# Last feed-forward layer: side work keyed by preparation index, with one pass over all steps

A Trainium2 kernel in Tile, reviewed for correctness before it was run.

## The reference

~~~python
import jax, jax.numpy as jnp
from jax import lax
import numpy as np
D_MODEL = 2048
BATCH = 1
SEQ = 256
DEPTH = 1
CHUNK = 64
D_MIX = D_MODEL
D_MLSTM = D_MIX // 2
MLSTM_HEADS = 4
MLSTM_HEAD_DIM = D_MLSTM // MLSTM_HEADS
D_RGLRU = D_MIX - D_MLSTM
RG_BLOCKS = 8
RG_BLOCK_DIM = D_RGLRU // RG_BLOCKS
CONV_WIDTH = 4
RG_C = 8.0
D_FF = 5632
FFN_WEIGHT = 0.5
ALPHA = float((2 * DEPTH) ** 0.25)
BETA = float((8 * DEPTH) ** -0.25)
LN_EPS = 1e-5
N_SUBLAYERS = 3
IN_COLS = 4 * D_MLSTM + 2 * MLSTM_HEADS + 2 * D_RGLRU
kernel_name = "hybrid_mlstm_rglru_macaron_block"
def _layer_norm(x, gain=None, bias=None):
    xf = x.astype(jnp.float32)
    mu = xf.mean(-1, keepdims=True)
    var = jnp.square(xf - mu).mean(-1, keepdims=True)
    y = (xf - mu) * lax.rsqrt(var + LN_EPS)
    if gain is not None:
        y = y * gain.astype(jnp.float32) + bias.astype(jnp.float32)
    return y.astype(x.dtype)
def _swiglu(u, w13, w2):
    g, v = jnp.split(u @ w13, 2, axis=-1)
    return (jax.nn.silu(g) * v) @ w2
def _mlstm(q, k, v, i_pre, f_pre):
    B, S, H, Dh = q.shape
    nc = S // CHUNK
    def to_chunks(t):
        t = t.astype(jnp.float32).reshape((B, nc, CHUNK, H) + t.shape[3:])
        return jnp.moveaxis(jnp.moveaxis(t, 1, 0), 3, 2)
    qc = to_chunks(q)
    kc = to_chunks(k) * (Dh ** -0.5)
    vc = to_chunks(v)
    li = to_chunks(i_pre)
    lf = to_chunks(jax.nn.log_sigmoid(f_pre.astype(jnp.float32)))
    tri = jnp.tril(jnp.ones((CHUNK, CHUNK), dtype=bool))
    def step(carry, xs):
        C, n, m = carry
        qb, kb, vb, lib, lfb = xs
        b = jnp.cumsum(lfb, axis=-1)
        d = b[..., :, None] - b[..., None, :] + lib[..., None, :]
        d = jnp.where(tri, d, -jnp.inf)
        inter = b + m[..., None]
        m_t = jnp.maximum(inter, d.max(-1))
        w_intra = jnp.exp(d - m_t[..., None])
        w_inter = jnp.exp(inter - m_t)
        s = jnp.einsum('bhtd,bhsd->bhts', qb, kb) * w_intra
        num = (w_inter[..., None] * jnp.einsum('bhtd,bhde->bhte', qb, C)
               + jnp.einsum('bhts,bhse->bhte', s, vb))
        den = w_inter * jnp.einsum('bhtd,bhd->bht', qb, n) + s.sum(-1)
        h = num / jnp.maximum(jnp.abs(den), jnp.exp(-m_t))[..., None]
        b_last = b[..., -1]
        w_log = b_last[..., None] - b + lib
        m_new = jnp.maximum(b_last + m, w_log.max(-1))
        decay = jnp.exp(b_last + m - m_new)
        w_s = jnp.exp(w_log - m_new[..., None])
        C = decay[..., None, None] * C + jnp.einsum('bhs,bhsd,bhse->bhde', w_s, kb, vb)
        n = decay[..., None] * n + jnp.einsum('bhs,bhsd->bhd', w_s, kb)
        return (C, n, m_new), h
    init = (jnp.zeros((B, H, Dh, Dh), jnp.float32),
            jnp.zeros((B, H, Dh), jnp.float32),
            jnp.zeros((B, H), jnp.float32))
    _, hs = lax.scan(step, init, (qc, kc, vc, li, lf))
    hs = jnp.transpose(hs, (1, 0, 3, 2, 4)).reshape(B, S, H, Dh)
    return hs.astype(v.dtype)
def _causal_depthwise_conv(x, w, b):
    S = x.shape[1]
    xp = jnp.pad(x, ((0, 0), (CONV_WIDTH - 1, 0), (0, 0)))
    y = b
    for tap in range(CONV_WIDTH):
        y = y + xp[:, tap:tap + S] * w[tap]
    return y
def _rg_lru(x, wa, ba, wx, bx, lam):
    B, S, C = x.shape
    xb = x.reshape(B, S, RG_BLOCKS, RG_BLOCK_DIM)
    r = jax.nn.sigmoid(jnp.einsum('bsnd,nde->bsne', xb, wa).reshape(B, S, C) + ba)
    i = jax.nn.sigmoid(jnp.einsum('bsnd,nde->bsne', xb, wx).reshape(B, S, C) + bx)
    log_a = -RG_C * r.astype(jnp.float32) * jax.nn.softplus(-lam.astype(jnp.float32))
    a = jnp.exp(log_a)
    u = jnp.sqrt(-jnp.expm1(2.0 * log_a)) * (i * x).astype(jnp.float32)
    def combine(left, right):
        a1, b1 = left
        a2, b2 = right
        return a1 * a2, a2 * b1 + b2
    _, h = lax.associative_scan(combine, (a, u), axis=1)
    return h.astype(x.dtype)
def setup_inputs(seed: int = 0) -> dict:
    key = jax.random.key(seed)
    ks = jax.random.split(key, 24)
    nrm = jax.random.normal
    f32 = jnp.float32
    x = nrm(ks[0], (BATCH, SEQ, D_MODEL), f32)
    c = nrm(ks[1], (BATCH, D_MODEL), f32)
    w_ada = nrm(ks[2], (DEPTH, D_MODEL, N_SUBLAYERS * 3 * D_MODEL), f32) * D_MODEL ** -0.5
    b_ada = 0.01 * nrm(ks[3], (DEPTH, N_SUBLAYERS * 3 * D_MODEL), f32)
    ffn1_w13 = nrm(ks[4], (DEPTH, D_MODEL, 2 * D_FF), f32) * D_MODEL ** -0.5
    ffn1_w2 = nrm(ks[5], (DEPTH, D_FF, D_MODEL), f32) * (D_FF ** -0.5 * BETA)
    w_in = nrm(ks[6], (DEPTH, D_MODEL, IN_COLS), f32) * D_MODEL ** -0.5
    f_start = 4 * D_MLSTM + MLSTM_HEADS
    b_in = 0.01 * nrm(ks[7], (DEPTH, IN_COLS), f32)
    b_in = b_in.at[:, f_start:f_start + MLSTM_HEADS].add(
        jnp.linspace(3.0, 6.0, MLSTM_HEADS, dtype=f32))
    mlstm_norm_g = 1.0 + 0.02 * nrm(ks[8], (DEPTH, MLSTM_HEADS, MLSTM_HEAD_DIM), f32)
    rg_conv_w = nrm(ks[9], (DEPTH, CONV_WIDTH, D_RGLRU), f32) * CONV_WIDTH ** -0.5
    rg_conv_b = 0.01 * nrm(ks[10], (DEPTH, D_RGLRU), f32)
    rg_wa = nrm(ks[11], (DEPTH, RG_BLOCKS, RG_BLOCK_DIM, RG_BLOCK_DIM), f32) * RG_BLOCK_DIM ** -0.5
    rg_ba = 0.01 * nrm(ks[12], (DEPTH, D_RGLRU), f32)
    rg_wx = nrm(ks[13], (DEPTH, RG_BLOCKS, RG_BLOCK_DIM, RG_BLOCK_DIM), f32) * RG_BLOCK_DIM ** -0.5
    rg_bx = 0.01 * nrm(ks[14], (DEPTH, D_RGLRU), f32)
    a_pow = jax.random.uniform(ks[15], (DEPTH, D_RGLRU), f32, 0.9, 0.999)
    p = a_pow ** (1.0 / RG_C)
    rg_lambda = jnp.log(p) - jnp.log1p(-p)
    w_out = nrm(ks[16], (DEPTH, D_MIX, D_MODEL), f32) * (D_MIX ** -0.5 * BETA)
    ffn2_w13 = nrm(ks[17], (DEPTH, D_MODEL, 2 * D_FF), f32) * D_MODEL ** -0.5
    ffn2_w2 = nrm(ks[18], (DEPTH, D_FF, D_MODEL), f32) * (D_FF ** -0.5 * BETA)
    ln_g = 1.0 + 0.02 * nrm(ks[19], (DEPTH, N_SUBLAYERS, D_MODEL), f32)
    ln_b = 0.01 * nrm(ks[20], (DEPTH, N_SUBLAYERS, D_MODEL), f32)
    return {"x": x, "c": c, "w_ada": w_ada, "b_ada": b_ada,
            "ffn1_w13": ffn1_w13, "ffn1_w2": ffn1_w2,
            "w_in": w_in, "b_in": b_in, "mlstm_norm_g": mlstm_norm_g,
            "rg_conv_w": rg_conv_w, "rg_conv_b": rg_conv_b,
            "rg_wa": rg_wa, "rg_ba": rg_ba, "rg_wx": rg_wx, "rg_bx": rg_bx,
            "rg_lambda": rg_lambda, "w_out": w_out,
            "ffn2_w13": ffn2_w13, "ffn2_w2": ffn2_w2,
            "ln_g": ln_g, "ln_b": ln_b}
def reference(x, c, w_ada, b_ada, ffn1_w13, ffn1_w2, w_in, b_in, mlstm_norm_g,
              rg_conv_w, rg_conv_b, rg_wa, rg_ba, rg_wx, rg_bx, rg_lambda, w_out,
              ffn2_w13, ffn2_w2, ln_g, ln_b):
    B, S, _ = x.shape
    H, Dh = MLSTM_HEADS, MLSTM_HEAD_DIM
    for l in range(DEPTH):
        mod = (jax.nn.silu(c) @ w_ada[l] + b_ada[l]).reshape(B, N_SUBLAYERS, 3, D_MODEL)
        shift, scale, gate = mod[:, :, 0], mod[:, :, 1], mod[:, :, 2]
        def modulate(h, s):
            return _layer_norm(h) * (1.0 + scale[:, s, None, :]) + shift[:, s, None, :]
        y = _swiglu(modulate(x, 0), ffn1_w13[l], ffn1_w2[l])
        x = _layer_norm(ALPHA * x + FFN_WEIGHT * gate[:, 0, None, :] * y, ln_g[l, 0], ln_b[l, 0])
        u = modulate(x, 1)
        proj = u @ w_in[l] + b_in[l]
        q, k, v, o, i_pre, f_pre, x_rg, g_rg = jnp.split(
            proj, [D_MLSTM, 2 * D_MLSTM, 3 * D_MLSTM, 4 * D_MLSTM,
                   4 * D_MLSTM + H, 4 * D_MLSTM + 2 * H,
                   4 * D_MLSTM + 2 * H + D_RGLRU], axis=-1)
        h_m = _mlstm(q.reshape(B, S, H, Dh), k.reshape(B, S, H, Dh),
                     v.reshape(B, S, H, Dh), i_pre, f_pre)
        h_m = (_layer_norm(h_m) * mlstm_norm_g[l]).reshape(B, S, D_MLSTM) * jax.nn.sigmoid(o)
        x_rg = _causal_depthwise_conv(x_rg, rg_conv_w[l], rg_conv_b[l])
        h_r = _rg_lru(x_rg, rg_wa[l], rg_ba[l], rg_wx[l], rg_bx[l], rg_lambda[l])
        h_r = h_r * jax.nn.gelu(g_rg)
        y = jnp.concatenate([h_m, h_r], axis=-1) @ w_out[l]
        x = _layer_norm(ALPHA * x + gate[:, 1, None, :] * y, ln_g[l, 1], ln_b[l, 1])
        y = _swiglu(modulate(x, 2), ffn2_w13[l], ffn2_w2[l])
        x = _layer_norm(ALPHA * x + FFN_WEIGHT * gate[:, 2, None, :] * y, ln_g[l, 2], ln_b[l, 2])
    return x
_drawn_inputs = setup_inputs
def setup_inputs(seed=0):
    import zlib
    import numpy as np
    out = dict(_drawn_inputs(seed))
    spreads = {}
    factors = {'b_ada': 4.294,
     'mlstm_norm_g': 8.0,
     'rg_conv_b': 8.0,
     'rg_ba': 8.0,
     'rg_bx': 8.0,
     'ln_b': 2.912}
    for name, (base, spread) in spreads.items():
        noise = np.random.default_rng([zlib.crc32(name.encode()), seed]).standard_normal(out[name].shape)
        drawn = base * np.exp(spread * noise) if base else spread * noise
        out[name] = __import__('jax').numpy.asarray(drawn.astype(out[name].dtype))
    for name, factor in factors.items():
        out[name] = (out[name] * factor).astype(out[name].dtype)
    return out
~~~

## The kernel before

This version passed the check below.

Parts that the change does not touch are left out, as marked.

~~~python
from contextlib import ExitStack, contextmanager
from itertools import chain
import numpy as np
import concourse.bass as bass
import concourse.tile as tile
from concourse import mybir
from concourse._compat import with_exitstack
from concourse.masks import make_identity
F32 = mybir.dt.float32
F32R = mybir.dt.float32r
AF = mybir.ActivationFunctionType
ALU = mybir.AluOpType
P = 128
D = 2048
S = 256
KT = D // P
NT = S // P
DFF = 5632
NFF = DFF // P
H = 4
DH = 256
CW = 4
RG_C = 8.0
ALPHA = float(2.0 ** 0.25)
EPS = 1e-5
GRP = 8
STAGES = (3, 4, 4, 5)
RAMP = 24
KEPT = 3
EARLY = ((0, 0), (0, 1), (1, 0), (1, 1))
RAMP_RATE = (1.0, 0.8, 1.0, 0.6)
FFN1_RATE = 0.88
MIX_RATE = 0.5
SLOT = 2176
DOUBLE = ()
BY_DMA = ()
AHEAD = 3
# ... lines 38 to 49 left out
def block_kernel(ctx: ExitStack, tc: tile.TileContext, a: dict, out: bass.AP):
    nc = tc.nc
    cst = ctx.enter_context(tc.tile_pool(name="cst", bufs=1))
    big = ctx.enter_context(tc.tile_pool(name="big", bufs=1))
    wp = ctx.enter_context(tc.tile_pool(name="wp", bufs=1))
    psp = ctx.enter_context(tc.tile_pool(name="psp", bufs=8, space=bass.MemoryType.PSUM))
    sm = ctx.enter_context(tc.tile_pool(name="sm", bufs=4))
    ph = ctx.enter_context(tc.tile_pool(name="ph", bufs=1))
    def slot(name, dtype=F32):
        return ph.tile([P, SLOT], dtype, tag="slot", bufs=6, name=name)
    def spare():
        return [slot(w, F32R)[:, 0:2048] for w in ("sh", "sl")]
    def bank(name):
        return psp.tile([P, 512], F32, tag="ps", name=name)
# ... lines 64 to 66 left out
    def raw_tile(name):
# ... lines 68 to 70 left out
        return wp.tile([P, 2048], F32, tag="raw", bufs=4, name=name)
# ... lines 72 to 79 left out
    def split(tile, act, low):
        raw, name, into = tile
        hi, lo = into() if into else [wp.tile([P, 2048], F32R, tag=w, bufs=3, name=w[0] + name) for w in ("hi", "lo")]
# ... lines 83 to 105 left out
    V, A, G, T, Q = (Pinned(e) for e in (nc.vector, nc.scalar, nc.gpsimd, nc.tensor, nc.sync))
# ... lines 107 to 114 left out
    ident = cst.tile([P, P], F32, name="ident")
    make_identity(nc, ident)
    mhalf = cst.tile([P, 1], F32, name="mhalf")
# ... lines 118 to 124 left out
    def row_tile(name):
        return big.tile([P, D], F32, tag="row", bufs=2, name=name)
    scb = row_tile("scb")
    sc = cst.tile([P, KT], F32, name="sc")
# ... lines 129 to 134 left out
    def tokens(name):
        return big.tile([P, NT, D], F32, tag="x", name=name)
    x = Held(tokens("x0"))
    u2 = big.tile([P, KT, 2, S], F32R, name="u2")
    uh, ul = u2[:, :, 0, :], u2[:, :, 1, :]
    badac = cst.tile([P, 3, 3, KT], F32, name="badac")
    adac = cst.tile([P, 3, 3, KT], F32, name="adac")
    modc = adac[:, :, 0:2, :]
    gate = Held(row_tile("gate0"))
    dr = ctx.enter_context(tc.tile_pool(name="dr", bufs=1, space=bass.MemoryType.DRAM))
    rowd = dr.tile([KT, P], F32, name="rowd")
    xd = dr.tile([P, NT, D], F32, name="xd")
# ... lines 147 to 166 left out
    def gate_rows(s, weight):
        ps = bank(f"adag{s}")
        nc.tensor.transpose(ps[0:KT, 0:P], adac[:, s, 2, :], ident)
        row = sm.tile([KT, P], F32, tag="grow", bufs=1, name=f"grow{s}")
# ... lines 171 to 175 left out
    def rstd_of(var, name):
        v = sm.tile([P, 1], F32, tag="ve", name="ve" + name)
        nc.gpsimd.tensor_scalar_add(v, var, EPS)
        r = sm.tile([P, 1], F32, tag="rs", name="rs" + name)
        nc.gpsimd.tensor_tensor(r, v, mhalf, op=ALU.pow)
        return r
    def modulate(s, ns, k0, k, act=nc.scalar, vec=nc.vector, kept=None):
        for kt in range(k0, k0 + k, 2):
# ... lines 184 to 189 left out
            u = sm.tile([P, 2, S], F32, tag="u", bufs=2, name=f"u{s}_{kt}")
# ... lines 191 to 214 left out
    def mov_t(ps, hl, acth, actl, k0, t, first, last, pe=nc.tensor, **kw):
# ... lines 216 to 223 left out
        return end
    def mov_u(ps, hl, k, t, first, last, between=lambda: None, both=True):
        hi, lo = hl
        tk = slice(t * P, (t + 1) * P)
# ... lines 228 to 240 left out
    def mov_w(pss, hl, acth, actl, k0, first, last, pe=nc.tensor):
        for t in range(NT):
            end = mov_t(pss[t], hl, acth, actl, k0, t, first, last, pe)
        return end
    def half(t):
        return lambda: [u[:, :, t * P:(t + 1) * P] for u in (uh, ul)]
    def rows(k):
        return lambda: [u2[:, i:i + 4].rearrange("p a w b -> p (a w b)") for i in (k, k + 4)]
    def residual(s, t, n, y, sts, add=None):
        c = slice(n * 512, (n + 1) * 512)
        g = sm.tile([P, 512], F32, tag="gy", bufs=2, name=f"gy{s}{t}{n}")
# ... lines 252 to 258 left out
    def rstd_in_order(var, nm, sign=1.0):
        v = sm.tile([P, 1], F32, tag="ve", name="ve" + nm)
        G.tensor_scalar(v, var, sign, EPS, op0=ALU.mult, op1=ALU.add)
        r = sm.tile([P, 1], F32, tag="rs", name="rs" + nm)
        G.tensor_tensor(r, v, mhalf, op=ALU.pow)
        return r
    def boundary(s, ps, hls, order, mm, sts, following, gated=False):
# ... lines 266 to 271 left out
        if following:
            late = [k for k in range(4) if k not in ready]
            fw.update((k, load(tiles[k], f"{nm}{k}")) for k in late)
            sbt = sm.tile([P, 2], F32, tag="sb", bufs=1, name=f"sb{s}")
# ... lines 276 to 282 left out
        def take(t, n):
            gy = ps[t, n]
            if not gated:
                gy = sm.tile([P, 512], F32, tag="gy", bufs=2, name=f"gy{s}{t}{n}")
# ... lines 287 to 292 left out
        def norm(t, early={}):
            mv = sm.tile([P, 2], F32, tag="mv", name=f"mvp{s}{t}")
            V.bn_aggr(mv, sts[t].rearrange("p a b -> p (a b)"))
            r = rstd_in_order(mv[:, 1:2], f"p{s}{t}")
            sq = sums[t] = sm.tile([P, 2, 4], F32, tag="sq", bufs=2, name=f"sq{s}{t}")
            if early:
                nm_ = sm.tile([P, 2], F32, tag="nb", name=f"nbn{s}{t}")
                A.mul(nm_[:, 0:1], mv[:, 0:1], -1.0)
                diag = sm.tile([P, 512], F32, tag="gy", bufs=2, name=f"dm{s}{t}")[:, 0:P]
# ... lines 302 to 309 left out
            for n in sorted(range(4), key=lambda n: n in early):
                c = cs[n]
                if following:
                    V.scalar_tensor_tensor(x[:, t, c], x[:, t, c], r, b[:, c], op0=ALU.mult, op1=ALU.add,
                                           accum_out=sq[:, 0, n:n + 1])
                    junk = sm.tile([P, 512], F32, tag="gy" if t else "u", bufs=2, name=f"junk{s}{t}{n}")
# ... lines 316 to 321 left out
            if following:
                tot = tots[t] = sm.tile([P, 4], F32, tag="tot", bufs=2, name=f"tot{s}{t}")
# ... lines 324 to 328 left out
                nm_ = sm.tile([P, 2], F32, tag="nb", name=f"nbn{s}{t}")
# ... lines 330 to 344 left out
        def u_of(t, pt, k, u=None, js=range(4)):
            if u is None:
                u = sm.tile([P, 4, P], F32, tag="u", bufs=2, name=f"u{s}{t}_{k}")
# ... lines 348 to 362 left out
        def place(name):
            return [wp.tile([P, 2048], F32R, tag=w, bufs=3, name=w[0] + name) for w in ("hi", "lo")]
# ... lines 365 to 372 left out
        def takes(t, ns):
            for n in ns:
                yield from take(t, n)
        def run(steps, m=100):
            for _ in range(m):
                if next(steps, steps) is steps:
# ... lines 379 to 433 left out
        us[0] = sm.tile([P, 4, P], F32, tag="u", bufs=2, name=f"u{s}0_0")
# ... lines 435 to 463 left out
        whole += [(nps, raws[k], k, j, k == fill[0] and j == 0, False) for k in fill for j in range(4)]
        for i, (ps, raw, k, j, first, last) in enumerate(whole):
            if has_time and i == turn_at:
                for n in ready:
                    mov_low(ps0, fw[n], n, 0)
            for n in {turn_at: (0,), turn_at + 1: (1, 3)}.get(i, ()):
                turn(1, n1, n)
            whole_t(ps, raw, un[k], j, first, last)
# ... lines 472 to 474 left out
        u_high(1, us[0], 0)
        high(raw_of[late[0]], hl[late[0]], 3, 4)
        low(raw_of[late[0]], hl[late[0]])
        u_low(1, us[0], 0)
        mov_u(ps1, hl[0], 0, 1, True, False)
# ... lines 480 to 482 left out
        mov_u(ps1, hl[1], 1, 1, False, False)
        two = len(late) > 1
        if two:
            high(raw_of[late[1]], hl[late[1]], 0, 1)
        us[2] = u_of(1, pt[2], 2)
        u_high(1, us[2], 2)
        u_low(1, us[2], 2)
        mov_u(ps1, hl[2], 2, 1, False, False)
        if two:
            high(raw_of[late[1]], hl[late[1]], 1, 2)
        us[3] = u_of(1, pt[3], 3)
        u_high(1, us[3], 3, two)
        if two:
            high(raw_of[late[1]], hl[late[1]], 2, 4)
            low(raw_of[late[1]], hl[late[1]])
        u_low(1, us[3], 3)
        mov_u(ps1, hl[3], 3, 1, False, True)
        more_hl = place(f"{nm}4")
        high(more[0], more_hl)
        low(more[0], more_hl)
        for k in late:
            u_high(0, un[k], k)
            u_low(0, un[k], k)
        fine[0] = False
        nxt.append(([ps0, ps1], nps, more_hl, raws))
    def met(passed, src, nm):
# ... lines 509 to 511 left out
        for k in range(4):
            if k:
                hl = split((raws[k], f"{nm}b{k}", None), nc.scalar, nc.vector) if k in raws else load_w(src[k], f"{nm}b{k}")
            if k in alone:
                mov_t(pss[0], hl, uh, ul, k * 4, 0, not raws and k == 0, k == alone[-1])
            mov_t(pss[1], hl, uh, ul, k * 4, 1, k == 0, k == 3)
        return pss
    def new_stats(s):
        return [sm.tile([P, 4, 6], F32, tag="sts", bufs=2, name=f"sts{s}{t}") for t in range(NT)]
    def ffn(s, w13, w2, start, following):
# ... lines 522 to 545 left out
        def swiglu(b, t, g, v):
            sg = sm.tile([P, 512], F32, tag="u", bufs=2, name=f"sg{s}{b}{t}")
# ... lines 548 to 550 left out
        def turn_one(end):
            if not to_turn:
                return
            b, t, sg = to_turn.pop(0)
            hth, htl = hts[4 * b // GRP]
            i = 4 * b % GRP
# ... lines 557 to 564 left out
            if to_make:
                swiglu(*to_make.pop(0))
        room = [r[:, 512 * i:512 * (i + 1)] for r in (*yacc, gate, x[:, 0, :], x[:, 1, :]) for i in range(4)]
        part = {}
        for b in range(RAMP // 4):
            if b != KEPT:
                for p in range(2):
                    part[b, p] = [room.pop(0) for _ in range(NT)]
        def ramp(ns):
            kept = {}
# ... lines 575 to 577 left out
            for st, k in enumerate(STAGES):
                credit[:] = 0.0, RAMP_RATE[st]
                first, last = st == 0, st == len(STAGES) - 1
                if last:
                    new_h(0)
                    new_h(1)
                held = {}
                hls = {} if first else {0: ahead}
                def tile_of(i):
                    if i not in hls:
                        hls[i] = split(load(a["w13_r"][n_w + i], f"ra{n_w + i}"),
                                       A if first else nc.scalar, V if wide[0] else nc.vector)
                    return hls[i]
                def banks(b, p):
                    if b == KEPT:
# ... lines 593 to 596 left out
                def products(b, p, pss, j0, j1, pe=nc.tensor):
                    order = [(t, j) for t in range(NT) for j in range(j0, j1)]
                    for t, j in order if b or p else sorted(order, key=lambda tj: tj[1]):
                        tk = slice(t * P, (t + 1) * P)
                        i = (2 * b + p) * k + j
                        hi, lo = tile_of(i // 4)
                        w = slice(i % 4 * 512, (i % 4 + 1) * 512)
                        go = j == 0 and (first or b != KEPT)
                        end = j == k - 1 and (last or b != KEPT)
                        pe.matmul(pss[t], uh[:, k0 + j, tk], hi[:, w], start=go, stop=False)
                        pe.matmul(pss[t], uh[:, k0 + j, tk], lo[:, w], start=False, stop=False)
                        mm = pe.matmul(pss[t], ul[:, k0 + j, tk], hi[:, w], start=False, stop=end)
                    return mm
                if first:
# ... lines 611 to 619 left out
                    us = sm.tile([P, 2, S], F32, tag="u", bufs=2, name="u0_0"), sm.tile([P, 2, S], F32, tag="u", bufs=2, name="u0_2")
                    def first_u(kt):
                        u = us[kt // 2][:, kt % 2, :]
                        A.activation(u, u if kt else turned[0], AF.Identity,
                                     bias=modc[:, 0, 0, kt:kt + 1], scale=modc[:, 0, 1, kt:kt + 1])
                    def cast_u(kt):
                        u = us[kt // 2][:, kt % 2, :]
# ... lines 627 to 654 left out
                for b in range(RAMP // 4):
                    for p in range(2):
                        if b == RAMP // 4 - 1 and p == (k > 2) and not last:
                            k1 = k0 + k
                            tile_of(3 * k - 1)
                            wide[0] = st < len(STAGES) - 2
                            ahead = load(a["w13_r"][n_w + 3 * k], f"ra{n_w + 3 * k}")
                            unsplit = [] if first else None
# ... lines 663 to 669 left out
                        else:
                            pss = banks(b, p)
                            with ExitStack() as stack:
                                for m in made if b < 2 else ():
                                    stack.enter_context(tc.issue_after(m.ins))
                                if st == 1 and (b, p) == (0, 0):
                                    for j in range(k):
                                        for t in range(NT):
# ... lines 678 to 684 left out
                        if b != KEPT:
                            for t in range(NT):
                                if first:
                                    A.copy(part[b, p][t], pss[t])
                                else:
                                    (nc.vector if last else V).tensor_add(part[b, p][t], part[b, p][t], pss[t])
                        if first and b < 2 and p:
                            tile_of(4 + b)
                        turn_one(end)
                    if last and b < 4:
                        g, v = (kept if b == KEPT else {p: part[b, p] for p in range(2)}).values()
                        for t in range(NT):
# ... lines 697 to 699 left out
        def g1(gi):
            grp = groups[gi]
            if gi == 2:
# ... lines 703 to 707 left out
                for t in range(NT):
                    swiglu(*to_make.pop(0))
                return
            if gi == 3:
# ... lines 712 to 716 left out
        def g2(gi):
            grp = groups[gi]
            hth, htl = hts[gi]
            nk = len(grp) // 4
            for n in range(4):
                c = slice(n * 512, (n + 1) * 512)
# ... lines 723 to 744 left out
                        end = mov_t(ps_last[t, n], hl, hth, htl, k * 4, t, k == 0, False)
                    if n or k:
                        turn_one(end)
        ramp(start)
        credit[:] = 0.0, FFN1_RATE
        g2(0)
        for gi in range(2, len(groups)):
            g1(gi)
            if gi == len(groups) - 2:
                ada_until(s, 2, KT - 1)
                gate_rows(s, 0.5)
                credit[0] -= 2.0
            if gi == len(groups) - 1:
                credit[:] = 0.0, 0.0
                g2_kept(gi - 1)
            else:
                g2(gi - 1)
                if gi == len(groups) - 2:
                    for t in range(NT):
                        for n in range(4):
                            residual(s, t, n, yacc[t][:, n * 512:(n + 1) * 512], None)
        ada_until(s + 1, 1, KT - 1)
        hth, htl = hts[len(groups) - 1]
        credit[:] = 0.0, 0.0
        fine[0] = True
        hls = [load_w(w2[(NFF // 4 - 1) * 4 + n], f"w2{s}l{n}", (spare, half(0), half(1), None)[n]) for n in range(4)]
        boundary(s, ps_last, hls, ((0, 1, 2, 3), (3, 0, 1, 2)),
                 lambda ps, t, n: mov_t(ps, hls[n], hth, htl, 0, t, False, True), sts, following)
    def last_ffn(s, w13, w2):
        n_b = NFF // 4
        yacc = []
        sts = new_stats(s)
        hts, to_turn = {}, []
        steps, extras = [], []
        fixed[0] = True
        credit[:] = 0.0, 0.0
        def step(pe, prep=None, after=None):
            steps.append((pe, prep, after))
        def flow():
            hls, late, n = {}, [], 0
            for i, (pe, prep, after) in enumerate(steps):
                for f in late:
                    f()
                while n < len(steps) and (n <= i or len(hls) < AHEAD):
                    if steps[n][1]:
                        hls[n] = steps[n][1]()
                        if extras and extras[0]:
                            extras.pop(0)()
                        elif extras:
                            extras.pop(0)
                    n += 1
                pe(hls.pop(i, None))
                late = after() or [] if after else []
            for f in late:
                f()
            steps.clear()
        def fresh(src, name, raw=None):
            return load(src, name, None, raw)
        def halves(tile, w="", into=None):
            return split((tile[0], tile[1] + w, into), A, V)
        def turn():
            def pe(_):
                b, t, sg = to_turn.pop(0)
                if b not in hts:
                    h = slot(f"ht{b}", F32R)[:, 0:2048].rearrange("p (w a b) -> p w a b", w=2, a=4)
                    hts[b] = h[:, 0], h[:, 1]
                now.append((b, t, bank(f"th{b}{t}")))
                for j in range(4):
                    T.transpose(now[0][2][:, j * P:(j + 1) * P], sg[:, j * P:(j + 1) * P], ident)
            def after():
                b, t, ps = now.pop()
                hth, htl = hts[b]
                tk = slice(t * P, (t + 1) * P)
                ps = ps.rearrange("p (a b) -> p a b", a=4)
                A.copy(hth[:, :, tk], ps)
                V.tensor_sub(htl[:, :, tk], ps, hth[:, :, tk].bitcast(F32))
            now = []
            step(pe, None, after)
        def x_step(kg, n, pss, k, last, after=None):
            def pe(hl):
                if n not in pss:
                    pss[n] = [bank(f"py{kg}_{n}_{t}") for t in range(NT)]
                mov_w(pss[n], hl, *hts[kg], 0, not k, last, T)
            step(pe, lambda: halves(fresh(w2[kg * 4 + n], f"w2{s}_{kg}_{n}")), after)
        def x_steps(kgs, ns):
            pss = {}
            def evac(n):
                if not yacc:
                    yacc.extend(slot(f"yacc{t}")[:, 0:D] for t in range(NT))
# ... lines 834 to 839 left out
            for n in ns:
                yield lambda n=n: x_step(kgs[0], n, pss, 0, False)
                yield lambda n=n: x_step(kgs[1], n, pss, 1, True, lambda: evac(n))
        def first_group(passed):
            pg, ps, hl0, _ = passed
# ... lines 845 to 849 left out
            def silu():
                for t in range(NT):
                    sg.append(sm.tile([P, 512], F32, tag="u", bufs=2, name=f"sg{s}0{t}"))
# ... lines 853 to 857 left out
            for k in range(4):
                step(lambda hl, k=k: pe(hl, k), (lambda k=k: halves(fresh(w13[4 + k], f"fv{s}b{k}"))) if k else None,
                     {0: silu, 3: done}.get(k))
        def plain_group(b):
            pss, sg = {}, []
# ... lines 863 to 866 left out
            def silu():
                for t in range(NT):
                    sg.append(sm.tile([P, 512], F32, tag="u", bufs=2, name=f"sg{s}{b}{t}"))
# ... lines 870 to 874 left out
            for p in range(2):
                for k in range(4):
                    step(lambda hl, p=p, k=k: pe(hl, p, k),
                         lambda p=p, k=k: halves(fresh(w13[8 * b + 4 * p + k], f"f{'gv'[p]}{s}_{b}{k}")),
                         (silu, done)[p] if k == 3 else None)
                    if not p and k in (1, 2):
                        turn()
        def sums(q, to):
            f = []
            def add(t):
                if not t:
                    f.append(raw_tile(f"sums{q}").rearrange("p (a b) -> p a b", b=P))
                tk, k = slice(t * P, (t + 1) * P), slice(8 * q, 8 * q + 8)
                V.tensor_add(f[0][:, 8 * t:8 * t + 8, :], uh[:, k, tk].bitcast(F32), ul[:, k, tk].bitcast(F32))
            def mix(half):
                a11, a12, a21, a22 = (f[0][:, 4 * i:4 * i + 4, :] for i in range(4))
                if not half:
                    V.tensor_sub(a22, a21, a22)
                    V.tensor_sub(a21, a21, a11)
# ... lines 894 to 900 left out
            def both():
                add(0)
                add(1)
            return [both, lambda: mix(0), lambda: mix(1), low]
        def in_x():
            both = big.tile([P, 2, KT, P], F32R, tag="x", name="ws0")
            return both[:, 0], both[:, 1]
        def in_slot():
            return [t.rearrange("p (a b) -> p a b", b=P) for t in (
                slot("ws1", F32R)[:, 0:2048], big.tile([P, D], F32R, tag="row", bufs=2, name="ws1l"))]
        def fast_group(b, quads, xs, plan, row_c):
# ... lines 912 to 917 left out
            def part(key, hl, h, k0, t, first, last, again=False):
                if first and key not in ps or (key == "1" and first):
                    ps[key] = bank(f"f{key}{b}")
                mov_t(ps[key], hl, *h, k0, t, first, last, T, skip_group_check=again)
            def normal(key, hl, h, k0, t):
                seen_[key] = n = seen_.get(key, 0) + 1
                part(key, hl, h, k0, t, n == 1, n == uses[key])
            def raw(q, k, row=False):
                n = f"fw{s}_{b}{2 * q + k}"
                return fresh(w13[i + 2 * q + k], n, row_tile(n) if row else None)
            def keep(key, tag, q, bk="1"):
                if q == 0:
                    f[key] = sm.tile([P, 512], F32, tag=tag, bufs=2, name=f"f{key}{s}{b}")
# ... lines 931 to 933 left out
            def end(w, q):
                later = []
                done[w] = done.get(w, 0) + 1
                if w == "P1":
                    keep("1", "u", q)
                elif w == "P6":
                    keep("2", "gy", q)
                elif w == "P7":
                    keep("3", "u", q)
                    if q:
                        V.tensor_add(f["5"], f["5"], f["3"])
                elif w == "P5" and q == quads - 1:
                    keep("5", "gy", 0, "5")
                elif w == "P3" and q:
                    V.tensor_add(f["2"], f["2"], f["5"])
                    V.tensor_add(f["2"], f["2"], ps["3"])
                elif w == "V" and q:
                    V.tensor_add(f["2"], f["2"], ps["5"])
                    V.tensor_add(f["5"], f["5"], ps["1"])
                for t, (key, g, v, first, last) in enumerate((("2", "1", "2", "P1", "P3"), ("4", "3", "5", "P7", "P7"))):
                    if ("g", t) not in made and seen_.get(key) == uses[key] and done.get(first) == quads:
                        made.add(("g", t))
                        V.tensor_add(f[g], f[g], ps[key])
                        A.activation(f[g], f[g], AF.Silu)
                    if ("g", t) in made and t not in made and done.get("V" if single else last) == (2 if single else quads):
                        made.add(t)
                        def product(t=t, g=g, v=v):
# ... lines 961 to 963 left out
                return later
            def prep(w, q):
                if w == "P1":
                    W["a", q] = raw(q, 0, q == 0)
# ... lines 968 to 1000 left out
            def pe(w, q, hl):
                ku = 8 * q
                if w == "P1":
                    part("1", hl, u, ku, 0, True, True)
                elif w == "P5":
                    normal("5", hl, ws[q], 12, 0)
                elif w == "P6":
                    part("1", hl, ws[q], 0, 0, False, True, True)
                elif w == "P3" and single:
                    part("5", hl, ws[q], 4, 0, False, False, True)
                elif w == "P3":
                    normal("3", hl, ws[q], 4, 0)
                elif w == "P7":
                    part("1", hl, ws[q], 8, 0, False, True, True)
                elif w == "P2":
                    normal("2", hl, u, ku + 4, 0)
                elif w == "P4":
                    normal("4", hl, u, ku + 4, 1)
                elif w == "G":
                    for t in range(NT):
                        normal("24"[t], hl, u, 8 + 4 * q, t)
                elif w == "V":
                    for t in range(NT):
                        part("51"[t], hl, u, 8 + 4 * q, t, False, q == 1, True)
            count = {}
            for w in plan.split():
                if w == "X":
                    next(xs)()
                elif w == "t":
                    turn()
                else:
                    q = count.get(w, 0)
                    count[w] = q + 1
                    step(lambda hl, w=w, q=q: pe(w, q, hl), lambda w=w, q=q: prep(w, q), lambda w=w, q=q: end(w, q))
        def spill():
            G.dma_start(xd, x.tile)
        def gated_sum(t):
            def go():
                for n in range(4):
                    c = slice(n * 512, (n + 1) * 512)
                    V.tensor_mul(yacc[t][:, c], yacc[t][:, c], gate[:, c])
                G.dma_start(yacc[t], xd[:, t, :], accum_op=ALU.add)
                if t == NT - 1:
                    x.tile = yacc
            return go
        def ada():
            ada_tile(V, raw=slot(f"ada{len(todo)}")[:, 0:D])
        ws = {}
        scale = [lambda t=t: A.mul(x[:, t, :], x[:, t, :], ALPHA) for t in range(NT)]
        first = sums(0, in_x)
        extras += [ada, scale[0], scale[1], spill, ada, ada, ada, ada, *first[:2], ada, *first[2:]]
        first_group(nxt.pop())
        plain_group(1)
        extras += [None if k % 3 else ada for k in range(30)]
        for b in range(2, n_b - 1, 2):
            kgs = (b - 2, b - 1)
            if b in DOUBLE:
                xs = x_steps(kgs, range(4))
                fast_group(b, 2, xs, D6, False)
                fast_group(b + 1, 1, xs, S2, False)
            else:
                xs = x_steps(kgs, range(4))
                for i in range(2):
                    fast_group(b + i, 1, xs, S4, b > 2 and not DOUBLE)
            if b == 2:
                flow()
                while todo:
                    ada()
                extras.clear()
                if DOUBLE:
                    extras += sums(1, in_slot)
        flow()
        gate_rows(s, 0.5)
        extras[:] = [None, None, None, None, gated_sum(0), None, gated_sum(1)]
        kgs = tuple(range(n_b - 3, n_b))
        pss, hls = {}, {}
        def gated(k, into=None):
            tile = fresh(w2[kgs[k] * 4 + 3], f"w2{s}l{k}")
            for c in range(0, D, 512):
                V.tensor_mul(tile[0][:, c:c + 512], tile[0][:, c:c + 512], gate[:, 1536:])
            hls[k] = halves(tile, "", into)
        def into_x(n):
            c = slice(n * 512, (n + 1) * 512)
            for t in range(NT):
                g = sm.tile([P, 512], F32, tag="gy", bufs=2, name=f"gy{s}{t}{n}")
                V.tensor_mul(g, pss[n][t], gate[:, c])
                V.tensor_add(x[:, t, c], x[:, t, c], g)
                V.bn_stats(sts[t][:, n, :], x[:, t, c])
        def end_steps():
            for n, k in ((0, 0), (0, 1), (1, 0), (1, 1), (0, 2), (1, 2), (2, 0), (2, 1), (2, 2)):
                yield lambda n=n, k=k: x_step(kgs[k], n, pss, k, k == 2, (lambda: into_x(n)) if k == 2 else None)
        es = end_steps()
        fast_group(n_b - 1, 1, es, S2, False)
        for i, e in enumerate(es):
            e()
            if i < 2:
                turn()
        extras += [None] * (16 - len(extras)) + [lambda: gated(1, half(0)), None, lambda: gated(2, half(1))]
        flow()
        fine[0] = True
        gated(0)
        fixed[0] = False
        def last(ps, t, n):
            for i in range(3):
                end = mov_t(ps, hls[i], *hts[kgs[i]], 0, t, i == 0, i == 2)
            return end
        boundary(s, {}, hls, ((3,), (3,)), last, sts, None, True)
    def log1p_exp_neg(dst, src, z, q):
        nc.vector.scalar_tensor_tensor(z, src, -1.0, src, op0=ALU.mult, op1=ALU.max)
        nc.scalar.activation(z, z, AF.Exp, scale=-1.0)
        nc.vector.tensor_scalar_add(q, z, 2.0)
        nc.vector.reciprocal(q, q)
        nc.vector.tensor_mul(z, z, q)
        nc.vector.tensor_mul(q, z, z)
        nc.vector.tensor_scalar_mul(dst, q, 1.0 / 17)
        for k in (15, 13, 11, 9, 7, 5, 3):
            nc.vector.scalar_tensor_tensor(dst, dst, 1.0 / k, q, op0=ALU.add, op1=ALU.mult)
        nc.vector.scalar_tensor_tensor(dst, dst, 1.0, z, op0=ALU.add, op1=ALU.mult)
        nc.vector.tensor_scalar_mul(dst, dst, 2.0)
    bq = cst.tile([P, 33], F32, name="bq")
    rgp = cst.tile([P, 8, 8], F32, name="rgp")
    spt = cst.tile([P, 5, 8], F32, name="spt")
    sp8, nsp8 = spt[:, 0, :], spt[:, 1, :]
    def softplus_lambda():
        lam = rgp[:, 7, :]
        log1p_exp_neg(sp8, lam, spt[:, 2, :], spt[:, 3, :])
        nc.vector.tensor_scalar(spt[:, 4, :], lam, -1.0, 0.0, op0=ALU.mult, op1=ALU.max)
        nc.vector.tensor_add(sp8, sp8, spt[:, 4, :])
        nc.vector.tensor_scalar_mul(sp8, sp8, RG_C)
        nc.vector.tensor_scalar_mul(nsp8, sp8, -1.0)
    def mixer(following):
# ... lines 1132 to 1138 left out
        def proj(i0, n, dst, after=None):
            for i in range(n):
# ... lines 1141 to 1143 left out
                nc.vector.tensor_add(dst[:, i, -S:], dst[:, i, -S:], ps[:, S:])
                if after and i in after:
                    after[i]()
        def brow(src, c, name):
            r = sm.tile([P, 512], F32, tag="gy", bufs=2, name=name)
            nc.scalar.dma_start(r, src[:, c].to_broadcast([P, 512]))
            return r
        for n in range(2):
            c = slice(n * 512, (n + 1) * 512)
            w = [a["w_vo"][8 + n * 4 + k] for k in range(4)]
            if n == 0:
                passed = nxt.pop()
                pss = passed[0]
                credit[:] = -2.0, MIX_RATE
# ... lines 1158 to 1170 left out
        hl = wp.tile([P, 2048], F32R, tag="hi", bufs=3, name="hif").rearrange("p (a b) -> p a b", b=P)
# ... lines 1172 to 1183 left out
        gcol = sm.tile([P, 64], F32, tag="gcol", bufs=1, name="gcol")[:, 0:8]
        emc = sm.tile([P, 8], F32, tag="emc", bufs=1, name="emc")
# ... lines 1186 to 1197 left out
        def gate_cols():
# ... lines 1199 to 1202 left out
            nc.vector.tensor_copy(gcol, pcol[:, 0:8])
            nc.scalar.activation(emc, pcol[:, 8:16], AF.Exp, scale=-1.0)
        xrt = slot("xr")
        xr = xrt[:, 0:8 * (S + 3)].rearrange("p (a b) -> p a b", a=8)
# ... lines 1207 to 1224 left out
        def recurrence():
            for n in range(0, 8, 2):
                b = slice(n, n + 2)
                nc.vector.tensor_mul(ii[:, b, :], ii[:, b, :], xc[:, b, :])
                for j in range(n, n + 2):
                    nc.scalar.activation(xc[:, j, :], rr[:, j, :], AF.Tanh, scale=sp8[:, j:j + 1])
                    nc.scalar.activation(rr[:, j, :], rr[:, j, :], AF.Exp, scale=nsp8[:, j:j + 1])
                sq = sm.tile([P, 2, S], F32, tag="u", bufs=2, name=f"sq{n}")
                nc.vector.tensor_mul(sq, rr[:, b, :], rr[:, b, :])
# ... lines 1234 to 1239 left out
        def rg_out():
            for n in range(0, 8, 2):
                b = slice(n, n + 2)
                t2 = sm.tile([P, 2, S], F32, tag="u", bufs=2, name=f"t2{n}")
                nc.vector.tensor_mul(t2, gg[:, b, :], gg[:, b, :])
                nc.vector.tensor_scalar(t2, t2, 0.044715, 1.0, op0=ALU.mult, op1=ALU.add)
                nc.vector.tensor_mul(t2, t2, gg[:, b, :])
                nc.scalar.activation(t2, t2, AF.Tanh, scale=float(np.sqrt(2.0 / np.pi)))
                nc.vector.scalar_tensor_tensor(t2, t2, 1.0, gg[:, b, :], op0=ALU.add, op1=ALU.mult)
                nc.vector.scalar_tensor_tensor(t2, t2, 0.5, hr[:, b, :], op0=ALU.mult, op1=ALU.mult)
# ... lines 1250 to 1259 left out
        ada_until(1, 2, KT - 1)
        gate_rows(1, 1.0)
        v = slot("v")[:, 0:NT * H * (DH + 1)].rearrange("p (t h d) -> p t h d", t=NT, h=H)
        for n in range(2):
# ... lines 1264 to 1292 left out
        def head_out(h, dw):
            for t in range(NT):
# ... lines 1295 to 1299 left out
                rd = sm.tile([P, 1], F32, tag="rd", name="rd" + nm)
# ... lines 1301 to 1304 left out
                st = sm.tile([P, 6], F32, tag="hst", name="hst" + nm)
                nc.vector.bn_stats(st, pn[:, 0:DH])
                mv = sm.tile([P, 2], F32, tag="hmv", name="hmv" + nm)
                nc.vector.bn_aggr(mv, st)
                ve = sm.tile([P, 1], F32, tag="hve", name="hve" + nm)
# ... lines 1310 to 1336 left out
        for h in range(H):
            qt_ = sm.tile([P, 2, S], F32, tag="u", bufs=2, name=f"qt{h}")
# ... lines 1339 to 1357 left out
        credit[:] = 0.0, 0.0
        for i, k in enumerate((2, 3, 0, 1)):
            out_tile(2, k, i == 0, i == 3)
        fine[0] = True
        order = ((2, 3, 0, 1), (2, 0, 3, 1))
        hls = {k: load_w(a["w_out"][k * 4 + 3], f"wo3{k}", {1: rows(8), 3: spare}.get(k)) for k in order[0]}
        def last(ps, t, n):
            for i, k in enumerate(order[t]):
                ah, al = (uh, ul) if k < 2 else (rh, rl)
                mov_t(ps, hls[k], ah, al, k % 2 * 4, t, i == 0, i == 3)
        boundary(s, {}, hls, ((3,), (3,)), last, sts, following)
    def start():
        for t in range(NT):
# ... lines 1371 to 1382 left out
        for t in range(NT):
            st = sm.tile([P, 4, 6], F32, tag="st", name=f"stx{t}")
            for n in range(4):
                V.bn_stats(st[:, n, :], x[:, t, n * 512:(n + 1) * 512])
            mv = sm.tile([P, 2], F32, tag="mv", name=f"mvx{t}")
            V.bn_aggr(mv, st.rearrange("p a b -> p (a b)"))
            r = rstd_of(mv[:, 1:2], f"x{t}")
            nb = sm.tile([P, 1], F32, tag="nb", name=f"nbx{t}")
# ... lines 1391 to 1394 left out
            A.mul(nb, mv[:, 0:1], -1.0)
            A.activation(nb, nb, AF.Copy, scale=r)
            mom.append((r, nb))
            c = slice(0, STAGES[0] * P)
            A.activation(n0[t][:, c], x[:, t, c], AF.Identity, bias=nb, scale=r)
            for j in range(STAGES[0]):
                T.transpose(turned[j][:, t * P:(t + 1) * P], n0[t][:, j * P:(j + 1) * P], ident)
# ... lines 1402 to 1404 left out
        def rest():
            c = slice(STAGES[0] * P, D)
            for t in range(NT):
                r, nb = mom[t]
                A.activation(n0[t][:, c], x[:, t, c], AF.Identity, bias=nb, scale=r)
        return n0, turned, spent, rest
    nxt = []
# ... lines 1412 to 1473 left out
def kernel(**inputs):
# ... lines 1475 to 1478 left out
    aps = {k[3:]: nc.dram_tensor(k, v.shape, mybir.dt.from_np(v.dtype), kind="ExternalInput").ap()
           for k, v in arrays.items()}
    o = nc.dram_tensor("out_dram", (S, D), F32, kind="ExternalOutput").ap()
# ... lines 1482 to 1486 left out
~~~

## The change

The last feed-forward layer runs its matmul steps through a software pipeline and places side work (scaling and spilling x, gate modulation tiles, Winograd sums, gate rows, gated sums) beside weight preparations. The change replaces the popped list, padded with `None`, by a dictionary filled through `beside`, which counts positions from the number of preparations queued so far. All steps then run in a single `flow()`, so look-ahead no longer drains after group 3 and after group 9. The gate row is built beside the end of group 9 instead of between two flows.

~~~diff
--- before.py
+++ after.py
@@ -774,31 +774,32 @@
         n_b = NFF // 4
         yacc = []
         sts = new_stats(s)
         hts, to_turn = {}, []
-        steps, extras = [], []
+        steps, extras, n_prep = [], {}, [0]
         fixed[0] = True
         credit[:] = 0.0, 0.0
         def step(pe, prep=None, after=None):
             steps.append((pe, prep, after))
+            n_prep[0] += prep is not None
+        def beside(fs, at=0, every=1):
+            for k, f in enumerate(fs):
+                extras[n_prep[0] + at + k * every] = f
         def flow():
-            hls, late, n = {}, [], 0
+            hls, late, n, m = {}, [], 0, 0
             for i, (pe, prep, after) in enumerate(steps):
                 for f in late:
                     f()
                 while n < len(steps) and (n <= i or len(hls) < AHEAD):
                     if steps[n][1]:
                         hls[n] = steps[n][1]()
-                        if extras and extras[0]:
-                            extras.pop(0)()
-                        elif extras:
-                            extras.pop(0)
+                        extras.get(m, lambda: None)()
+                        m += 1
                     n += 1
                 pe(hls.pop(i, None))
                 late = after() or [] if after else []
             for f in late:
                 f()
-            steps.clear()
         def fresh(src, name, raw=None):
             return load(src, name, None, raw)
         def halves(tile, w="", into=None):
             return split((tile[0], tile[1] + w, into), A, V)
@@ -1047,12 +1048,12 @@
             ada_tile(V, raw=slot(f"ada{len(todo)}")[:, 0:D])
         ws = {}
         scale = [lambda t=t: A.mul(x[:, t, :], x[:, t, :], ALPHA) for t in range(NT)]
         first = sums(0, in_x)
-        extras += [ada, scale[0], scale[1], spill, ada, ada, ada, ada, *first[:2], ada, *first[2:]]
+        beside([scale[0], scale[1], spill, ada, ada, ada, ada, *first[:2], ada, *first[2:]])
         first_group(nxt.pop())
         plain_group(1)
-        extras += [None if k % 3 else ada for k in range(30)]
+        beside([ada] * 10, 3, 3)
         for b in range(2, n_b - 1, 2):
             kgs = (b - 2, b - 1)
             if b in DOUBLE:
                 xs = x_steps(kgs, range(4))
@@ -1061,18 +1062,12 @@
             else:
                 xs = x_steps(kgs, range(4))
                 for i in range(2):
                     fast_group(b + i, 1, xs, S4, b > 2 and not DOUBLE)
-            if b == 2:
-                flow()
-                while todo:
-                    ada()
-                extras.clear()
-                if DOUBLE:
-                    extras += sums(1, in_slot)
-        flow()
-        gate_rows(s, 0.5)
-        extras[:] = [None, None, None, None, gated_sum(0), None, gated_sum(1)]
+            if b == 2 and DOUBLE:
+                beside(sums(1, in_slot), -4)
+        beside([lambda: gate_rows(s, 0.5)], -4)
+        beside([gated_sum(0), gated_sum(1)], 4, 2)
         kgs = tuple(range(n_b - 3, n_b))
         pss, hls = {}, {}
         def gated(k, into=None):
             tile = fresh(w2[kgs[k] * 4 + 3], f"w2{s}l{k}")
@@ -1094,9 +1089,9 @@
         for i, e in enumerate(es):
             e()
             if i < 2:
                 turn()
-        extras += [None] * (16 - len(extras)) + [lambda: gated(1, half(0)), None, lambda: gated(2, half(1))]
+        beside([lambda: gated(1, half(0)), lambda: gated(2, half(1))], -4, 2)
         flow()
         fine[0] = True
         gated(0)
         fixed[0] = False
~~~

## The check

The check is the build for the chip, then a run in the instruction-level simulator with its race detector on. The run must end, and the outputs must be finite and agree with the reference within bounds. The ways it can end:

A. it passes
B. a data race: two accesses to the same memory (SBUF, PSUM or DRAM) that nothing orders, a PSUM bank conflict among them
C. a semaphore race: a wait that different increments can meet, or an increment or clear that is not ordered with a wait and can change what the wait sees
D. deadlock or hang: instructions wait on each other for ever, whether the build finds the cycle, the simulator stops, or the run times out
E. NaN or inf turns up in an output or on the way
F. wrong values: finite, but they differ from the reference by more than the check allows
G. a read of memory that was never written or still holds another tile's data, or an access out of bounds
H. the build refuses the kernel: no space, an operand or instruction that the hardware rules do not allow, or a check of the builder such as low-precision accumulation
I. the chip stops the program with an error

## The review, before the run

**Index arithmetic.** `first_group` queues 3 preparations (`if k`) and `plain_group(1)` queues 8, so `n_prep` is 11. A single-quad group has P1–P7, two G and two V. Two S4 groups share the eight steps of `x_steps`, so each has 15 preparations. Group 2 starts at 11, group 4 at 41 and group 10 at 131. The first list takes keys 0–11, the ten `ada` calls take 14, 17, …, 41, and `gate_rows` takes 127. The gated sums take 135 and 137. Group 10 plus the seven remaining end steps is 20, so the two `gated` calls take 147 and 149. No key collides or lies past the end. The last four land at the same relative indices as before (4, 6, 16, 18).

**Late binding.** Steps now run after the loop over `b` has ended. `x_steps(kgs, …)` and `fast_group(b, …)` hold their own parameters, and the inner lambdas bind `n=n`, `w=w`, `q=q`. `end_steps` reads the outer `kgs` and `pss` only after their final assignment. Safe.

**ws[0] and x.** Scale (0, 1) and spill (2) precede `both` (7) and `low` (11). The first matmul on `ws[0]` belongs to a later group 2 step. The "x" slot is written only after the spill in code. Safe.

**yacc and gated_sum.** When preparation 135 runs, `len(hls) < AHEAD` leaves at most two earlier preparations outstanding. Every group 9 step and its `evac` has therefore been emitted. The gate row of key 127 is earlier still. Safe.

**Row slots (2).** `scb` holds one until the last `ada`, now at key 41, directly after group 4's first preparation. From group 4, `row_c` puts another raw weight in a row tile. If P1's preparation loaded only "a", the final `ada` would precede that load and `scb` would be released. If P1 also loaded "c", the load would wait for `scb` with the `ada` load queued behind it, which would deadlock. The visible line loads only `W["a", q]`.

At key 127, `gate2` needs "a" or "c" of group 9 to be dead. Four preparations from the end this is likely, since G and V steps do not use them, but the plan string is not shown.

**"slot" (6).** Near key 41 the live tiles are ht0, ht1, ht2, two yacc and one `ada`, six in all. The next `ada` reuses the previous one's slot, and ht3 comes after ht0 and ht1 are done. Unchanged in kind.

**PSUM (8 banks).** At key 127 the live banks are three of the fast group, two `py` and at most one `th`. `adag2` takes another and its copy releases it. Its transpose has its own bank, so it clears no other group's written-bits, which the Trainium skill's PSUM page describes as cleared per bank and quadrant.

**Count of ada tiles: least trust.** The old list made 1 + 4 + 1 + 10 = 16 calls within 41 preparations, followed by `while todo: ada()`. The new one makes 4 + 1 + 10 = 15 and has no drain. The gate of sublayer 2 has KT = 16 tiles. If all 16 are still in `todo` on entry, one column of `adac[:, 2, 2, :]` is never written and `gate_rows` would carry NaN into 128 output columns.

Against that, the mixer runs `credit[:] = -2.0, MIX_RATE` over roughly fifty loads after an FFN at rate 0.88. A rough sum gives about 131 tiles made before this layer, against 128 needed. Credit may thus already have made some gate tiles. Dropping exactly one call together with the drain fits a known remainder of 15, but requires `ada_tile` to have tolerated an empty `todo` before. That body is not shown.

**Numerics.** No product or accumulation order changes.

Chances: A 0.57, B 0.02, C 0.01, D 0.09, E 0.19, F 0.03, G 0.06, H 0.02, I 0.01.

Forecast: A

## The result

The version produced NaN or inf.

~~~text
NonfiniteError: adag2_12052 has 128 nan elements, 6.25%
~~~

## The repair

A later version passed the same check. Against the failing version:

~~~diff
--- before.py
+++ after.py
@@ -1027,38 +1027,41 @@
             for w in plan.split():
                 if w == "X":
                     next(xs)()
                 elif w == "t":
                     turn()
                 else:
                     q = count.get(w, 0)
                     count[w] = q + 1
                     step(lambda hl, w=w, q=q: pe(w, q, hl), lambda w=w, q=q: prep(w, q), lambda w=w, q=q: end(w, q))
-        def spill():
-            G.dma_start(xd, x.tile)
         def gated_sum(t):
             def go():
                 for n in range(4):
                     c = slice(n * 512, (n + 1) * 512)
                     V.tensor_mul(yacc[t][:, c], yacc[t][:, c], gate[:, c])
                 G.dma_start(yacc[t], xd[:, t, :], accum_op=ALU.add)
                 if t == NT - 1:
                     x.tile = yacc
             return go
         def ada():
             ada_tile(V, raw=slot(f"ada{len(todo)}")[:, 0:D])
         ws = {}
-        scale = [lambda t=t: A.mul(x[:, t, :], x[:, t, :], ALPHA) for t in range(NT)]
-        first = sums(0, in_x)
-        beside([scale[0], scale[1], spill, ada, ada, ada, ada, *first[:2], ada, *first[2:]])
+        def scaled(t):
+            def go():
+                ada()
+                A.mul(x[:, t, :], x[:, t, :], ALPHA)
+                if t == NT - 1:
+                    G.dma_start(xd, x.tile)
+            return go
+        beside([scaled(0), scaled(1), ada, ada, ada, *sums(0, in_x), ada, ada])
         first_group(nxt.pop())
         plain_group(1)
-        beside([ada] * 10, 3, 3)
+        beside([ada] * 9, 3, 3)
         for b in range(2, n_b - 1, 2):
             kgs = (b - 2, b - 1)
             if b in DOUBLE:
                 xs = x_steps(kgs, range(4))
                 fast_group(b, 2, xs, D6, False)
                 fast_group(b + 1, 1, xs, S2, False)
             else:
                 xs = x_steps(kgs, range(4))
                 for i in range(2):
~~~

## Which parts matter

Each of these was run through the same check:

- only the part of the repair at lines 1050 to 1055 (from `scale = [lambda t=t: A.mul(x[:, t, :], x[:, t, :], ALPHA) for t in ran`) of the failing version: passed the check

## Why

**The fault.** The change lost one of the sixteen calls that make the last layer's gate modulation tiles. It also deleted the loop that would have made up the loss.

Before the change, the list `extras += [ada, scale[0], scale[1], spill, ada, ada, ada, ada, *first[:2], ada, *first[2:]]` holds 1 + 4 + 1 = 6 `ada` entries. The comprehension `[None if k % 3 else ada for k in range(30)]` adds 10 more. That is 16 calls in 41 preparations (3 + 8 + 30), followed by `while todo: ada()`. `KT` is 2048 / 128 = 16, the number of gate columns.

After the change, `beside([scale[0], scale[1], spill, ada, ada, ada, ada, *first[:2], ada, *first[2:]])` holds 4 + 1 = 5. `beside([ada] * 10, 3, 3)` holds 10. That makes 15, and nothing drains `todo`.

**How the message arises.** All 15 calls have keys of at most 41, and `gate_rows(s, 0.5)` has key 127, so the order of the two is not the trouble. `gate_rows` transposes `adac[:, s, 2, :]`, which is 128 by 16, into `ps[0:KT, 0:P]`, which is 16 × 128 = 2048 elements. One column of `adac` that was never written becomes one row of 128 NaN. 128 / 2048 is 6.25%, which is exactly `adag2_12052 has 128 nan elements, 6.25%`.

One missing column after 15 calls fits a `todo` of 16 entries on entry to the layer, with one column per call.

**The repair.** `scaled(0)` and `scaled(1)` each call `ada()`, and the list adds three and then two more, which makes 7. `beside([ada] * 9, 3, 3)` adds 9, for 16 in all. The keys are 0 to 10, then 14, 17, …, 38.

The part run alone covers lines 1050 to 1055, meaning both `beside` lists and `scaled`. It passed. The only repair lines outside it remove `def spill()`, which is dead once `scaled` issues the DMA itself. It has nothing to do with the fault.

Within the part, by the counts above, the sixteenth call is what removes the NaN; it was not run apart from the rest. Packing the scaling and the spill beside an `ada` makes room in the 11 preparations and moves the last call from key 41 to 38. It does not by itself explain a missing column. Putting the dropped `ada` back at the head of the failing version's first list, which would then take keys 0 to 12, should also do: not run.

This is a cure, because the column is now written before it is read. It is a cure by hand count, though. The drain did not come back, so a change in how many `ada` calls the lists make could open the gap again: not run.

**Not settled.** The body of `ada_tile` is left out. Which column was missing, what the call does on an empty `todo`, and whether the old drain ever ran a trip are not shown.

## On a chip

It would do harm on a chip too: by the code and the message, 128 entries of the last gate row would come from an SBUF column this kernel never set, so they would be made from whatever lay there, and the final layer norm would spread the error along each token's row. The NaN itself comes from the simulator's fill of unwritten memory; what the chip would hold in that column is not shown.

## The review in hindsight

The review found the fault and worked it out almost in full: 16 calls against 15, the drain gone, "one column of `adac[:, 2, 2, :]` is never written", NaN in 128 columns. It then forecast A and gave E only 0.19.

The step that went wrong is "A rough sum gives about 131 tiles made before this layer, against 128 needed. Credit may thus already have made some gate tiles." That sum rests on a rate over "roughly fifty loads" and on credit rules in lines left out, with a margin of three tiles. The next step, "fits a known remainder of 15", took the new number as evidence for itself.

The printed code leaned the other way. The version that passed made 16 calls by fixed positions, and `KT` is 16. A remainder of 16 explains that count with no further assumption. A remainder of 15 needs `ada_tile` to accept an empty `todo`, as the review itself noted. With the drain deleted there was no printed line left that could close the suspicion.

The rest of its index arithmetic holds as far as the code is printed (127 rests on 15 preparations per group, and the plan string `S4` is not shown): the keys 0–11, 14–41 and 127 are what show that order was not the cause.

## What to carry to other kernels

When a change rewrites a schedule of side work, count each kind of call before and after and compare it with the number of pieces the consumer reads. A dropped call and a deleted catch-all such as `while todo: ada()` must be judged together, because the catch-all can hide a shortfall in the calls. In a non-finite report, turn the element count and percentage into a shape: here 128 of 2048 fitted exactly one column of sixteen.
